# A change to a kernel

A Trainium2 kernel in raw Bass. Each change is traced through the code before it is run; then its result is given, and at the end why.

## The inputs

From the reference program:

~~~python
D_MODEL = 1024
BATCH = 1
SEQ = 512
DEPTH = 2
N_MIXERS = 2
N_NSA_LAYERS = (DEPTH + 1) // 2
N_RG_LAYERS = DEPTH // 2
EPS = 1e-6
NSA_HEADS = 16
NSA_GROUPS = 4
NSA_HPG = NSA_HEADS // NSA_GROUPS
HEAD_DIM = 64
CMP_STRIDE = 16
CMP_BLOCK = 2 * CMP_STRIDE
CMP_HIDDEN = 256
SEL_BLOCK = 64
SEL_TOP_N = 8
WINDOW = 512
Q_BLOCK = 128
N_BRANCH = 3
Q_DIM = NSA_HEADS * HEAD_DIM
KV_DIM = NSA_GROUPS * HEAD_DIM
NSA_IN = Q_DIM + 6 * KV_DIM + N_BRANCH * NSA_HEADS
RNN_WIDTH = 1408
RNN_BLOCKS = 16
RNN_BLOCK_W = RNN_WIDTH // RNN_BLOCKS
CONV_WIDTH = 4
RG_C = 8.0
FFN_HIDDEN = ((8 * D_MODEL // 3 + 255) // 256) * 256
N_ATTN_LAYERS = (DEPTH + 1) // 2
N_RWKV_LAYERS = DEPTH // 2
DA_HEADS = 8
DA_HEAD_DIM = D_MODEL // (2 * DA_HEADS)
DA_QBLOCK = 128
RMS_EPS = 1e-5
RW_HEAD = 64
RW_HEADS = D_MODEL // RW_HEAD
RW_DECAY_LORA = max(32, int(round(1.8 * D_MODEL ** 0.5 / 32)) * 32)
RW_AAA_LORA = max(32, int(round(1.8 * D_MODEL ** 0.5 / 32)) * 32)
RW_GN_EPS = 64e-5
def setup_inputs(seed=0):
    out = dict(first_inputs(seed))
    for name, value in second_inputs(seed + 1).items():
        if name != "x":
            out[name + "_2"] = value
    return out
def setup_inputs(seed=0):
    import zlib
    import numpy as np
    out = dict(_drawn_inputs(seed))
    spreads = {}
    factors = {'nsa_cmp_pos': 3.14,
     'nsa_q_gain': 5.862,
     'nsa_k_gain': 5.378,
     'rg_b_a': 8.0,
     'rg_b_x': 8.0,
     'attn_subln_g_2': 6.655,
     'rw_w1_2': 8.0,
     'rw_w2_2': 8.0,
     'rw_a0_2': 5.053,
     'rw_k_k_2': 7.627,
     'rw_k_a_2': 5.778,
     'rw_lnx_g_2': 21.73,
     'rw_lnx_b_2': 25.229,
     'moe_rg_b_2': 4.776,
     'moe_re_b_2': 6.945}
    for name, (base, spread) in spreads.items():
        noise = np.random.default_rng([zlib.crc32(name.encode()), seed]).standard_normal(out[name].shape)
        drawn = base * np.exp(spread * noise) if base else spread * noise
        out[name] = __import__('jax').numpy.asarray(drawn.astype(out[name].dtype))
    for name, factor in factors.items():
        out[name] = (out[name] * factor).astype(out[name].dtype)
    return out
~~~

## The kernel

This version passes the check below. Parts that the changes do not touch are left out, as marked.

~~~python
import math
from contextlib import ExitStack
import concourse.bass as bass
from concourse import mybir
F32 = mybir.dt.float32
F32R = mybir.dt.float32r
BF16 = mybir.dt.bfloat16
I32 = mybir.dt.int32
U32 = mybir.dt.uint32
P = 128
SEQ = 512
D = 1024
KD = D // P
TC = SEQ // P
# ... lines 15 to 28 left out
        self.eng, self.sem, self.n, self.base = eng, sem, 0, None
# ... lines 30 to 62 left out
class EarlyWeights:
    def __init__(self, B, name, st, kt, cols, loads, tile=None, head=0, second=False, side="left"):
        self.B, self.head = B, head
# ... lines 66 to 73 left out
        if head:
            self.hi = st.enter_context(B.nc.sbuf_tensor(name + "_h0", [P, head, cols], F32R, side=side))
            self.lo = st.enter_context(B.nc.sbuf_tensor(name + "_l0", [P, head, cols], F32R, side=side))
# ... lines 77 to 89 left out
def dense(B, name, n, tiles, kt, kp, width, loads, x, act_body=None, dve_body=None, unrolled=False, xhi=None, xlo=None, is_split=False, pool_body=None, dve_head=None, norm=None, early=None, sp_tail=None, slots=None, coming=None):
# ... lines 91 to 101 left out
        ps = st.enter_context(nc.psum_tensor(name + "_ps", [P, 2 * tiles, SEQ], F32))
# ... lines 103 to 268 left out
class RmsModulate:
    def __init__(self, B, name, st, gain, layer, part, scaled, rstd, summed_early=False):
        nc = B.nc
        self.summed_early = summed_early
        self.B, self.gain, self.layer, self.part, self.t, self.rstd = B, gain, layer, part, scaled, rstd
        self.coef = st.enter_context(nc.sbuf_tensor(name + "_coef", [P, KD], F32))
        self.ps = st.enter_context(nc.psum_tensor(name + "_ps", [P, SEQ], F32))
        self.act_squared, self.dve_squared = B.sem(name + "_act_squared"), B.sem(name + "_dve_squared")
        self.summed, self.rooted, self.coef_ready, self.inverted, self.spreaded, self.scaled = (B.sem(f"{name}_{s}") for s in (
            "summed", "rooted", "coef_ready", "inverted", "spreaded", "scaled"))
# ... lines 279 to 281 left out
        B = self.B
# ... lines 283 to 285 left out
        B = self.B
# ... lines 287 to 289 left out
        B = self.B
# ... lines 291 to 301 left out
        B = self.B
# ... lines 303 to 305 left out
        B = self.B
# ... lines 307 to 309 left out
        B, ALU = self.B, self.B.ALU
        B.nc.vector.scalar_tensor_tensor(out=self.coef[:], in0=B.modT[:, self.layer, self.part + 1], scalar=1.0,
                                         in1=B.cols(self.gain, self.layer * KD, KD), op0=ALU.add, op1=ALU.mult).then_inc(self.coef_ready, 1)
# ... lines 313 to 318 left out
    def scale(self, dve, k):
        B, ALU = self.B, self.B.ALU
        B.nc.vector.scalar_tensor_tensor(out=self.t[:, k], in0=B.xT[:, k], scalar=self.coef[:, k:k + 1], in1=self.ps[:],
                                         op0=ALU.mult, op1=ALU.mult).then_inc(self.scaled, 1)
    def remainder(self, k, xlo, xhi):
        B, ALU = self.B, self.B.ALU
        return B.nc.vector.scalar_tensor_tensor(out=xlo, in0=self.t[:, k], scalar=B.modT[:, self.layer, self.part, k:k + 1],
                                                in1=xhi.bitcast(F32), op0=ALU.add, op1=ALU.subtract)
def constants(B, norm, early):
    nc, A = B.nc, B.A
    ACT, ALU = B.ACT, B.ALU
    with ExitStack() as st:
        ps = st.enter_context(nc.psum_tensor("c_ps", [P, 7, 512], F32))
# ... lines 332 to 340 left out
        B.cmp_mask = st.enter_context(nc.sbuf_tensor("c_cmp_mask", [P, TC, 32], F32))
        B.router_loaded = nc.alloc_semaphore("router_loaded")
        B.y_dram = nc.dram_tensor("expert_rows", (ROOM * BLK, D), F32, kind="Internal").ap()
        pool_chain, turned, taken, masks_zero = B.sem("c_pool_chain"), B.sem("c_turned"), B.sem("c_taken"), B.sem("c_masks_zero")
        block = st.enter_context(nc.Block())
        B.vec = {}
        dmas = []
        for tile, rows in enumerate(B.vector_rows):
# ... lines 349 to 460 left out
def add_mixed(B, layer, part, tiles=2):
# ... lines 462 to 468 left out
def ffn(B, layer, next_weights=None):
# ... lines 470 to 473 left out
    with ExitStack() as st:
        with ExitStack() as s2:
            normed = s2.enter_context(nc.sbuf_tensor(f"ffn{layer}_normed", [P, KD, SEQ], F32))
            rstd = s2.enter_context(nc.sbuf_tensor(f"ffn{layer}_rstd", [P, SEQ], F32))
# ... lines 478 to 484 left out
        with ExitStack() as s2:
# ... lines 486 to 488 left out
            gated = s2.enter_context(nc.sbuf_tensor(f"ffn{layer}_silu", [P, 2, SEQ], F32))
# ... lines 490 to 509 left out
def nsa(B):
# ... lines 511 to 522 left out
    with ExitStack() as st:
# ... lines 524 to 552 left out
        with ExitStack() as s2:
# ... lines 554 to 556 left out
            rstd = s2.enter_context(nc.sbuf_tensor("cp_rstd", [24, SEQ], F32))
# ... lines 558 to 568 left out
            def rows(v, s):
# ... lines 570 to 585 left out
            turned, v_taken, squared, summed, rooted, root_inverted, q_scaled, inverted = (B.sem("cp_" + s) for s in (
# ... lines 587 to 590 left out
            spread, scaled, heads_ready, r_hi = (B.sem("cp_" + s) for s in ("spread", "scaled", "heads_ready", "r_hi"))
# ... lines 592 to 710 left out
            def _(dve):
# ... lines 712 to 726 left out
                def scale(u):
# ... lines 728 to 774 left out
def nsa_attention(B, projT, kz, kcz, vnat, vcz, gates, ohi, olo, early):
    nc, A, ACT, ALU = B.nc, B.A, B.ACT, B.ALU
    X = mybir.AxisListType.X
# ... lines 778 to 782 left out
    with ExitStack() as st:
# ... lines 784 to 798 left out
        scored, maxed, exped, inverted, normed, turned = (B.sem("na_" + s) for s in ("scored", "maxed", "exped", "inverted", "normed", "turned"))
# ... lines 800 to 964 left out
        def _(act):
            def exps(v):
# ... lines 967 to 970 left out
                for h in range(2):
                    nc.scalar.activation(prob[:, v % 2, h, 0:(i + 1) * P], psS[:, v % 2, h, 0:(i + 1) * P], ACT.Exp,
                                         bias=negm[:, v % 2, h:h + 1], accum_out=sums[:, v % 2, h:h + 1]).then_inc(exped, 1)
# ... lines 974 to 1015 left out
def rg_lru(B):
# ... lines 1017 to 1021 left out
    with ExitStack() as st:
# ... lines 1023 to 1096 left out
        with ExitStack() as s2:
# ... lines 1098 to 1112 left out
            products, decayed, squared, widened, rooted, scanned, y_ready, y_split = (B.sem("rga_" + s) for s in (
# ... lines 1114 to 1250 left out
ALPHA = (2 * 2) ** 0.25
# ... lines 1252 to 1268 left out
def diff_attention(B, early_in, right):
# ... lines 1270 to 1273 left out
    N = KD * TC
    LAST = TC - 1
    with ExitStack() as st:
# ... lines 1277 to 1280 left out
        with ExitStack() as s2:
# ... lines 1282 to 1296 left out
            scored, maxed, exped, combined, turned, taken, valued, o_taken, squared, v_turned, v_taken = (B.sem("da_" + x) for x in (
                "scored", "maxed", "exped", "combined", "turned", "taken", "valued", "o_taken", "squared", "v_turned", "v_taken"))
            summed, varied, rooted, scaled, o_turned, hi_taken, lo_taken, lam_prod, lam_summed, lam_exp, chain_sem = (B.sem("da_" + x) for x in (
                "summed", "varied", "rooted", "scaled", "o_turned", "hi_taken", "lo_taken", "lam_prod", "lam_summed", "lam_exp", "chain"))
# ... lines 1301 to 1315 left out
            def _(pe):
                def scores(v):
# ... lines 1318 to 1320 left out
                    for c in range(2):
                        h = slice(c * HD, (c + 1) * HD)
# ... lines 1323 to 1353 left out
                def turn_out(n):
                    pe.wait_ge(scaled, n + 1)
# ... lines 1356 to 1366 left out
                for u in range(N):
                    n, i = u // TC, u % TC
                    if u + 2 < N:
# ... lines 1370 to 1377 left out
                value(N - 1)
# ... lines 1379 to 1381 left out
            def _(act):
                def exps(v):
# ... lines 1384 to 1386 left out
                    for c in range(2):
                        nc.scalar.activation(prob[:, v % 2, c, 0:keys(v)], psS[:, v % 2, c, 0:keys(v)], ACT.Exp,
                                             bias=negm[:, v % 2, c:c + 1], accum_out=sums[:, c, v:v + 1]).then_inc(exped, 1)
                def take_values(n):
# ... lines 1391 to 1393 left out
                    nc.scalar.activation(vnat[:, n % 2], psV[:], ACT.Copy).then_inc(v_taken, 1)
                def square(n):
                    act.wait_ge(o_taken, n + 1)
                    if n:
                        act.wait_ge(summed, n)
                    nc.scalar.activation(sq[:], onat[:, n], ACT.Square).then_inc(squared, 1)
                def root(half):
                    act.wait_ge(varied, half + 1)
                    part = slice(16 * half, 16 * half + 16)
                    nc.scalar.activation(ssq[:, part], ssq[:, part], ACT.Sqrt, scale=1.0 / P, bias=B.eps_ln[:, 0:1]).then_inc(rooted, 1)
                def take_out(n):
                    act.wait_ge(o_turned, n + 1)
                    nc.scalar.activation(ohi[:, n], psV[:].rearrange("p i q -> p (i q)"), ACT.Copy, scale=gain).then_inc(hi_taken, 1)
# ... lines 1407 to 1410 left out
                for u in range(N):
                    n, i = u // TC, u % TC
                    if u + 1 < N:
# ... lines 1414 to 1417 left out
                    nc.scalar.activation(diffT[:, u % 2, 0:keys(u)], psT[:, u % 2, 0:keys(u)], ACT.Copy).then_inc(taken, 1)
# ... lines 1419 to 1432 left out
            def _(dve):
# ... lines 1434 to 1449 left out
                def sum_squares(n):
                    dve.wait_ge(squared, n + 1)
                    nc.vector.tensor_reduce(ssq[:, TC * n:TC * (n + 1)], sq[:], mybir.AxisListType.X, ALU.add).then_inc(summed, 1)
                def variances(half):
                    part = slice(16 * half, 16 * half + 16)
                    dve.wait_ge(summed, 4 * (half + 1))
# ... lines 1456 to 1458 left out
                def factors(half):
                    part = slice(16 * half, 16 * half + 16)
                    dve.wait_ge(rooted, half + 1)
                    chain.link(nc.vector.reciprocal(ssq[:, part], ssq[:, part]))
                    chain.link(nc.vector.scalar_tensor_tensor(out=lead[:, part], in0=lead[:, part], scalar=1.0 - LAMBDA_INIT, in1=ssq[:, part], op0=ALU.mult, op1=ALU.mult))
                def scale(n):
                    f = lead[:, TC * n:TC * (n + 1)].unsqueeze(2).broadcast_to([P, TC, P])
                    nc.vector.tensor_tensor(onat[:, n], onat[:, n], f, ALU.mult).then_inc(scaled, 1)
# ... lines 1467 to 1477 left out
                for u in range(N):
                    n, i = u // TC, u % TC
                    combine(u)
                    if u + 2 < N:
# ... lines 1482 to 1490 left out
                    if i == 2 and n >= 4:
                        scale(n - 4)
# ... lines 1493 to 1499 left out
                for n in range(4, KD):
                    scale(n)
# ... lines 1502 to 1506 left out
GROUPS, EPG = 4, 8
EXPERTS = GROUPS * EPG
HID = D // 2
BLK = 32
# ... lines 1511 to 1514 left out
def norm_moe(B, layer, gain, bias, mixer=None):
    nc, A, ACT, ALU = B.nc, B.A, B.ACT, B.ALU
    N = f"moe{layer}_"
    X = mybir.AxisListType.X
    y_dram = B.y_dram
    KH = HID // P
    with ExitStack() as st:
        sb = lambda s, name, shape, dt=F32: s.enter_context(nc.sbuf_tensor(N + name, shape, dt))
# ... lines 1523 to 1526 left out
        with ExitStack() as s2:
# ... lines 1528 to 1534 left out
            before = sb(s2, "before", [P, P])
# ... lines 1536 to 1553 left out
            rows_of = lambda c: B.xT[:, :, c * P:(c + 1) * P]
            sq = (room[:, 0, 0:SEQ], room[:, 1, 0:SEQ])
            mean, rstd = room[:, 2, 0:P], room[:, 2, P:2 * P]
            ps = s2.enter_context(nc.psum_tensor(N + "ps", [P, 8, 512], F32))
# ... lines 1558 to 1562 left out
            summed, mean_taken, averaged, centred, squared, varied, rooted, inverted, spreaded = (B.sem(N + s) for s in (
                "summed", "mean_taken", "averaged", "centred", "squared", "varied", "rooted", "inverted", "spreaded"))
            scaled, normed, logits_summed, logits_taken = (B.sem(N + s) for s in ("scaled", "normed", "logits_summed", "logits_taken"))
            x_turned, x_taken, logits_done, chain_sem, pool_chain = (B.sem(N + s) for s in ("x_turned", "x_taken", "logits_done", "chain", "pool_chain"))
            g_shifted, g_exped, e_shifted, e_exped, picked, ranked = (B.sem(N + s) for s in ("g_shifted", "g_exped", "e_shifted", "e_exped", "picked", "ranked"))
            cur_ready, hot_compared, hot_ready, x_gathered, plan_ready = (B.sem(N + s) for s in ("cur_ready", "hot_compared", "hot_ready", "x_gathered", "plan_ready"))
            loaded = [B.sem(f"{N}loaded{u}") for u in range(UNITS)]
            keyed, rank_summed, placed, begin_summed, order_ready, plan_summed = (B.sem(N + s) for s in (
                "keyed", "rank_summed", "placed", "begin_summed", "order_ready", "plan_summed"))
            y_stored = [B.sem(f"{N}y_stored{s}") for s in range(2)]
            gu_done = [B.sem(f"{N}gu_done{a}") for a in range(2)]
            all_stored = B.sem(N + "all_stored")
            x_ready, silu_done, h_made, h_ready, down_done, y_taken = (B.sem(N + s) for s in (
# ... lines 1576 to 1597 left out
            def _(sp):
                w_gu, w_down = A["moe_w_gu_2"], A["moe_w_down_2"]
                def load(u, e):
                    part = u % PARTS
                    if part == 2:
                        place = ring[:, u % UNITS].rearrange("p (a m) n -> p a (m n)", a=2)
                        rows = w_down[layer][bass.ds(e, 1)].rearrange("o (a p m) n -> p (o a) (m n)", a=2, p=P)
                    else:
                        place = ring[:, u % UNITS].rearrange("p k n -> p (k n)")
                        rows = w_gu[layer][bass.ds(e, 1), part * HID:(part + 1) * HID].rearrange("o (p k) n -> p (o k n)", p=P)
                    sp.dma_start(place, rows).then_inc(loaded[u % UNITS], 16)
# ... lines 1609 to 1630 left out
            def _(pe):
                for k in range(KD):
                    last = sum_by_chunk(B, psM, B.xT[:, k], k)
                last.then_inc(summed, 1)
                pe.wait_ge(mean_taken, 1)
                spread_chunks(B, psM, mean).then_inc(averaged, 1)
                for k in range(KD):
                    pe.wait_ge(squared, k + 1)
                    sum_by_chunk(B, psV, sq[k % 2], k).then_inc(varied, 1)
                pe.wait_ge(inverted, 1)
                spread_chunks(B, psV, rstd).then_inc(spreaded, 1)
# ... lines 1642 to 1644 left out
                for k in range(KD):
                    pe.wait_ge(normed, k + 1)
                    for q in range(2):
                        last = nc.tensor.matmul(psLT[q], B.wr[:, layer, k], B.xT[:, k, q * 256:(q + 1) * 256], start=False, stop=(k == KD - 1))
                last.then_inc(logits_summed, 1)
                def turn_rows(u):
# ... lines 1651 to 1653 left out
                    for k in range(4):
                        last = nc.tensor.transpose(ps[:, 4 + u % 4, k * P:(k + 1) * P], B.xT[:, 4 * q + k, c * P:(c + 1) * P], B.ident[:])
# ... lines 1656 to 1659 left out
                for c in range(TC):
                    rows = slice(HD * (c // 2), HD * (c // 2) + GROUPS + EXPERTS)
                    last = nc.tensor.transpose(psL[c // 2][:, c % 2, 0:36], LT[rows, (c % 2) * P:(c % 2 + 1) * P], B.ident[rows, rows])
# ... lines 1663 to 1723 left out
            def _(act):
                act.wait_ge(summed, 1)
                nc.scalar.activation(mean, psM[:, 0:P], ACT.Copy).then_inc(mean_taken, 1)
                for k in range(KD):
# ... lines 1728 to 1730 left out
                    nc.scalar.activation(sq[k % 2], B.xT[:, k], ACT.Square).then_inc(squared, 1)
                act.wait_ge(varied, KD)
                nc.scalar.activation(rstd, psV[:, 0:P], ACT.Sqrt, bias=B.eps_ln[:, 0:1]).then_inc(rooted, 1)
                for k in range(KD):
                    act.wait_ge(scaled, k + 1)
                    nc.scalar.activation(B.xT[:, k], B.xT[:, k], ACT.Identity, bias=B.cols(bias, layer * KD + k, 1),
                                         scale=B.cols(gain, layer * KD + k, 1)).then_inc(normed, 1)
                act.wait_ge(logits_summed, 1)
                for q in range(2):
                    nc.scalar.activation(LT[q * HD:q * HD + GROUPS + EXPERTS], psLT[q], ACT.Copy).then_inc(logits_taken, 1)
                for u in range(2 * TC):
                    c, q = u // 2, u % 2
                    act.wait_ge(x_turned, u + 1)
                    nc.scalar.activation(rows_of(c)[:, 4 * q:4 * q + 4].rearrange("p g (k i) -> p g k i", k=KH),
                                         ps[:, 4 + u % 4].rearrange("p (g i k) -> p g k i", g=4, k=KH), ACT.Copy).then_inc(x_taken, 1)
# ... lines 1746 to 1749 left out
                def gate_and_store(b, s, j):
# ... lines 1751 to 1756 left out
                    nc.scalar.activation(y[:, s], psY, ACT.Copy).then_inc(y_taken, 1)
                    act.wait_ge(y_taken, b + 2)
                    for q in range(4):
                        rows = y_dram[:, q * 256:(q + 1) * 256].rearrange("(b t) n -> t b n", t=BLK)[:, bass.ds(b, 1)].rearrange("t o n -> t (o n)")
                        act.dma_start(rows, y[q * BLK:(q + 1) * BLK, s]).then_inc(y_stored[s], 16)
# ... lines 1762 to 1767 left out
            def _(dve):
# ... lines 1769 to 1773 left out
                for k in range(KD):
                    V.tensor_tensor(B.xT[:, k], B.xT[:, k], psM, ALU.subtract).then_inc(centred, 1)
# ... lines 1776 to 1781 left out
                dve.wait_ge(rooted, 1)
                V.reciprocal(rstd, rstd).then_inc(inverted, 1)
                dve.wait_ge(spreaded, 1)
                dve.wait_ge(centred, KD)
                for k in range(KD):
                    V.tensor_tensor(B.xT[:, k], B.xT[:, k], psV, ALU.mult).then_inc(scaled, 1)
# ... lines 1788 to 1819 left out
                head, some = slice(0, EXPERTS), slice(FIXED, EXPERTS)
# ... lines 1821 to 1859 left out
                    V.transpose(scratch[:, 0:KD * BLK], psX).then_inc(x_ready, 1)
                turn_x(0)
                make_hot(1)
                link(V.tensor_copy(dest[:].rearrange("p k c -> p (k c)"), destf[:]))
                dve.wait_ge(g_exped, 1)
                link(V.tensor_reduce(g1[:, 7], g4[:, 1], X, ALU.add))
                link(V.reciprocal(g1[:, 7], g1[:, 7]))
                dve.wait_ge(e_exped, 1)
                link(V.tensor_scalar(g1[:, 8], g1[:, 6], 1.0, None, ALU.add))
                link(V.reciprocal(g1[:, 8], g1[:, 8]))
                link(V.tensor_tensor(gate[:, 0], g1[:, 7], g1[:, 8], ALU.mult))
                link(V.tensor_tensor(gate[:, 1], gate[:, 0], g1[:, 6], ALU.mult))
                def gate_and_turn(b, s, j):
                    for a in range(2):
                        dve.wait_ge(silu_done, b * 2 + a + 1)
                        V.tensor_tensor(h[:, a].rearrange("p (m i) -> p i m", m=2), gated[:, a].rearrange("p (i m) -> p i m", m=2),
                                        psGU[:, a, HD:P].rearrange("p (i m) -> p i m", m=2), ALU.mult).then_inc(h_made, 1)
                        dve.wait_ge(h_made, b * 2 + a + 1)
                        V.transpose(hT[:, a * HD:(a + 1) * HD], h[:, a]).then_inc(h_ready, 1)
                    turn_x(b + 1)
                    make_hot(b + 2)
                each_pair(dve, gate_and_turn)
        if layer:
            combine_and_store(B, N, y_dram, dest, gate)
            return
        B.recycle()
        mixer(B, dest, gate)
def combine_and_store(B, N, y_dram, dest, gate):
    nc, ACT, ALU = B.nc, B.ACT, B.ALU
    with ExitStack() as st:
        sb = lambda name, shape: st.enter_context(nc.sbuf_tensor(N + "e_" + name, shape, F32))
        yg, sq, done = sb("yg", [P, 2, TC, D]), sb("sq", [P, D]), sb("done", [P, TC, D])
        gain, bias = sb("gain", [P, D]), sb("bias", [P, D])
        scaled_ident, gate_diag = sb("scaled_ident", [P, P]), sb("gate_diag", [P, TC, P])
# ... lines 1894 to 1901 stand in the diff
        def _(pool):
            for c in range(TC):
# ... lines 1904 to 1927 stand in the diff
                for h in range(2):
                    cols = slice(h * SEQ, (h + 1) * SEQ)
                    last = nc.tensor.matmul(ps[:, c, cols], gate_diag[:, c], yg[:, 0, c, cols], start=False, stop=True)
                last.then_inc(weighed, 1)
            pe.wait_ge(ident_ready, 1)
            scaled_rows(0)
            for c in range(1, TC):
                scaled_rows(c)
                first_rows(c - 1)
            first_rows(TC - 1)
# ... lines 1938 to 1949 stand in the diff
            for c in range(TC):
                nc.vector.tensor_scalar(gate_diag[:, c], B.ident[:], one(gate[:, 0], c), None, ALU.mult).then_inc(diag_ready, 1)
            def join(c):
                dve.wait_ge(weighed, c + 1)
                dve.wait_ge(got[1][c], 16)
                nc.vector.scalar_tensor_tensor(out=yg[:, 1, c], in0=yg[:, 1, c], scalar=one(gate[:, 1], c), in1=ps[:, c], op0=ALU.mult, op1=ALU.add,
                                               accum_out=one(total, c)).then_inc(summed, 1)
                dve.wait_ge(summed, c + 1)
                nc.vector.tensor_scalar(one(less, c), one(total, c), -1.0 / D, None, ALU.mult).then_inc(centre_ready, 1)
            def gained_rows(c):
                dve.wait_ge(centre_ready, c + 1)
                nc.vector.scalar_tensor_tensor(out=done[:, c], in0=yg[:, 1, c], scalar=one(less, c), in1=gain[:], op0=ALU.add, op1=ALU.mult).then_inc(gained, 1)
# ... lines 1962 to 1967 stand in the diff
                for h in range(parts):
                    cols = slice(h * n, (h + 1) * n)
                    nc.vector.scalar_tensor_tensor(out=done[:, c, cols], in0=done[:, c, cols], scalar=one(rstd, c), in1=bias[:, cols], op0=ALU.mult, op1=ALU.add).then_inc(finished, 1)
            dve.wait_ge(rows_loaded, 32)
            join(0)
            for c in range(TC):
                gained_rows(c)
                if c < TC - 1:
                    join(c + 1)
                finish(c, 2 if c == TC - 1 else 1)
CH = 64
NCH = SEQ // CH
DECAY = math.exp(-0.5)
def rwkv_operands(B, dest, gate, AR, K, Bt, Vn, bonus, scale, l_dram, xt_dram, x_dram):
    nc, A, ACT, ALU = B.nc, B.A, B.ACT, B.ALU
    At, R, S = AR[:, 0], AR[:, 1], AR[:, 1]
    KEY, REC, VAL = 0, 1, 2
    MU = {"a": 4, "w": 3, KEY: 1, REC: 0, VAL: 2}
    WHICH = {KEY: 1, REC: 0, VAL: 2}
    STEPS = 3 * KD
    FLAT = 32 * 32 + 32
    ORDER = (KEY, "a", "w", REC, VAL)
    with ExitStack() as st:
        sb = lambda s, name, shape, dt=F32: s.enter_context(nc.sbuf_tensor("ro_" + name, shape, dt))
        xx = Vn[:].rearrange("p u c d -> p u (c d)")
        late = sb(st, "late", [P, 16 * SEQ])
        part = lambda at, n: late[:, at * SEQ:(at + n) * SEQ]
        ring = part(0, 3).rearrange("p (q n) -> p q n", q=3)
        sq, t = (part(at, 2).rearrange("p (q n) -> p q n", q=2) for at in (3, 5))
        keep = part(7, 1)
        d, e = (part(at, 4).rearrange("p (a b n) -> p a b n", a=2, b=2) for at in (8, 12))
        a1, w1 = (part(at, 1).rearrange("p (k n) -> p k n", k=KD) for at in (7, 8))
        a2, w2 = part(9, 2)[0:64], part(11, 2)[0:64]
        hid_a, hid_w = part(13, 1)[0:64], part(14, 1)[0:64]
# ... lines 2002 to 2012 left out
        ps = st.enter_context(nc.psum_tensor("ro_ps", [P, 8, SEQ], F32))
# ... lines 2014 to 2022 left out
        keyed, k_taken, squared, summed, rooted, inverted, spread = (B.sem("ro_" + x) for x in (
            "keyed", "k_taken", "squared", "summed", "rooted", "inverted", "spread"))
        differed, exped, bonused, bonus_summed, bonus_ready, r_taken, b_decayed, finished, decayed = (B.sem("ro_" + x) for x in (
            "differed", "exped", "bonused", "bonus_summed", "bonus_ready", "r_taken", "b_decayed", "finished", "decayed"))
# ... lines 2027 to 2030 left out
        PQ = KD // 2
        lower, upper = slice(0, HD), slice(HD, P)
# ... lines 2033 to 2037 left out
        total, less, spare, root, rstd, shift = (sb(st, "ln_" + x, [P, TC]) for x in ("total", "less", "spare", "root", "rstd", "shift"))
        got = [[B.sem(f"ro_ln_got{k}{c}") for c in range(TC)] for k in range(2)]
        x_taken, weighed, joined, centre_ready, row_squared, row_rooted, row_inverted, shift_ready, scaled, scaled_rest, turned, normed = (
            B.sem("ro_ln_" + x) for x in ("x_taken", "weighed", "joined", "centre_ready", "squared", "rooted", "inverted",
                                          "shift_ready", "scaled", "scaled_rest", "turned", "normed"))
        one = lambda T, c: T[:, c:c + 1]
        at = lambda c: slice(c * P, (c + 1) * P)
# ... lines 2045 to 2047 left out
        def _(sp):
            for s in range(STEPS):
# ... lines 2050 to 2066 left out
                if s == 2 * KD + 5:
                    sp.wait_ge(l_stored[0], 16)
                    sp.wait_ge(finished, KD)
# ... lines 2070 to 2081 left out
        def _(pe):
# ... lines 2083 to 2095 left out
            def sum_squares(u):
                pe.wait_ge(squared, u + 1)
                nc.tensor.matmul(psN, B.half_in[:, u, 0:16], sq[:, u % 2], start=(u == 0), stop=(u == KD - 1)).then_inc(summed, 1)
            def spread_norm(u):
                pe.wait_ge(inverted, 1)
                if u >= 2:
                    pe.wait_ge(finished, u - 1)
# ... lines 2103 to 2112 left out
            def turn_values(u):
# ... lines 2114 to 2116 left out
                for c in range(NCH):
                    for h in range(2):
                        half = slice(h * HD, (h + 1) * HD)
                        last = nc.tensor.matmul(psV[half, u % 2, c], V[:, u % 2, c * CH:(c + 1) * CH], B.ident[:, half], start=True, stop=True)
                last.then_inc(v_turned, 1)
            def chunk_products(g, j):
                jj = 4 * g + j
                pe.wait_ge(finished, KD)
# ... lines 2125 to 2129 left out
                for q in range(2):
                    ch = slice((2 * j + q) * CH, (2 * j + q + 1) * CH)
                    for m in range(PQ):
                        for h, rows in enumerate((lower, upper)):
                            at = (q * PQ + m) * CH
                            last = nc.tensor.matmul(ps[rows, 2 + 2 * (jj % 2) + h, at:at + CH], At[rows, PQ * g + m, ch], Bt[rows, PQ * g + m, ch], start=True, stop=True)
# ... lines 2136 to 2155 left out
            for c in range(TC):
                pe.wait_ge(scaled, c + 1)
# ... lines 2158 to 2192 left out
        def _(act):
            def row_root(c):
                act.wait_ge(centre_ready, c + 1)
                if c:
                    act.wait_ge(row_squared, c)
                nc.scalar.activation(away, yg[:, 0, c], ACT.Square, bias=one(less, c), accum_out=one(spare, c)).then_inc(row_squared, 1)
                act.wait_ge(row_squared, c + 1)
                nc.scalar.activation(one(root, c), one(spare, c), ACT.Sqrt, scale=1.0 / D, bias=B.eps_ln[:, 0:1]).then_inc(row_rooted, 1)
            def scale_row(c, n):
                act.wait_ge(shift_ready, c + 1)
                nc.scalar.activation(yg[:, 0, c, 0:n], yg[:, 0, c, 0:n], ACT.Identity, scale=one(rstd, c), bias=one(shift, c)).then_inc(scaled, 1)
            def normed_tile(k):
                act.wait_ge(turned, k + 1)
                nc.scalar.activation(B.xT[:, k], ps[:, k], ACT.Identity, bias=B.cols("ln2_b_2", k, 1), scale=B.cols("ln2_g_2", k, 1)).then_inc(normed, 1)
            def split_weights(s):
# ... lines 2208 to 2210 left out
                nc.scalar.activation(whi[:, s % 2], w[:, s % 2], ACT.Copy).then_inc(w_hi_done, 1)
            def split_tile(q, k):
# ... lines 2213 to 2219 left out
                nc.scalar.activation(xhi[:, k], ring[:, n % 3], ACT.Copy).then_inc(x_hi_done, 1)
            def take_outs(u):
                for q, (out, bias) in enumerate(((Bt, "rw_a0_2"), (S, "rw_w0_2"))):
                    act.wait_ge(out_done, 2 * u + q + 1)
                    nc.scalar.activation(out[:, u], psO[:, q], ACT.Sigmoid, bias=B.cols(bias, u, 1)).then_inc(out_taken, 1)
            def exponents(u):
                act.wait_ge(differed, u + 1)
                if u >= 2:
                    act.wait_ge(finished, u - 1)
                    act.wait_ge(decayed, u - 1)
                else:
                    act.wait_ge(summed, KD)
                nc.scalar.activation(e[:, u % 2, 0], d[:, u % 2, 0], ACT.Exp, scale=-DECAY)
                nc.scalar.activation(e[:, u % 2, 1], d[:, u % 2, 0], ACT.Exp, scale=DECAY)
                nc.scalar.activation(e2[:, u % 2], d[:, u % 2, 1], ACT.Exp, scale=-DECAY).then_inc(exped, 1)
            def take_values(u):
                act.wait_ge(v_turned, u + 1)
                nc.scalar.activation(Vn[:, u], psV[:, u % 2], ACT.Copy).then_inc(v_taken, 1)
            nc.scalar.activation(one(root, LAST), B.eps_ln[:, 0:1], ACT.Sqrt)
            for c in range(TC):
                nc.scalar.activation(xrow[:, c].rearrange("p (b i k) -> p b i k", b=KD, k=4), B.xT[:, :, at(c)].rearrange("p b (k i) -> p b i k", k=4), ACT.Copy,
                                     scale=ALPHA).then_inc(x_taken, 1)
# ... lines 2242 to 2257 left out
            nc.scalar.activation(hid_a[:], psHa, ACT.Copy).then_inc(activated, 1)
            act.wait_ge(ring_read, 2 * KD)
            nc.scalar.activation(hid_w[:], psHw, ACT.Tanh).then_inc(activated, 1)
            for s in range(STEPS):
# ... lines 2262 to 2265 left out
                if q == KEY:
                    take_outs(u)
                    act.wait_ge(keyed, u + 1)
                    if u >= 2:
                        act.wait_ge(summed, u - 1)
                    nc.scalar.activation(sq[:, u % 2], At[:, u], ACT.Square).then_inc(squared, 1)
                if q == REC:
                    if s + 2 < STEPS:
                        split_weights(s + 2)
                    if u == 0:
                        act.wait_ge(summed, KD)
                        nc.scalar.activation(inv[:], psN, ACT.Sqrt, scale=float(HD)).then_inc(rooted, 1)
# ... lines 2278 to 2280 left out
                if q == VAL:
                    if u == 0:
                        act.wait_ge(mid_ready, 1)
                        nc.scalar.activation(mid[:], mid[:], ACT.Exp, scale=-DECAY).then_inc(mid_ready, 1)
                    if u == 1:
                        act.wait_ge(bonus_summed, KD)
                        nc.scalar.activation(kn[:], psK, ACT.Copy, scale=float(HD)).then_inc(bonus_ready, 1)
# ... lines 2288 to 2290 left out
                    nc.scalar.activation(V[:, u % 2], proj[:, s % 2], ACT.Copy).then_inc(v_copied, 1)
                    if u:
                        take_values(u - 1)
                    for g, j in scan_work.get(u, ()):
# ... lines 2295 to 2297 left out
                        nc.scalar.activation(l_place(j)[lower], ps[lower, 2 + 2 * (j % 2)], ACT.Copy).then_inc(l_act, 1)
# ... lines 2299 to 2302 left out
        def _(pool):
# ... lines 2304 to 2307 left out
            for k in range(KD):
                pool.wait_ge(normed, k + 1)
                nc.gpsimd.tensor_scalar(xx[:, k, 0:1], B.xT[:, k, 0:1], -1.0, None, ALU.mult)
                nc.gpsimd.tensor_tensor(xx[:, k, 1:], B.xT[:, k, 0:SEQ - 1], B.xT[:, k, 1:], ALU.subtract).then_inc(shifted, 1)
# ... lines 2312 to 2317 left out
        def _(dve):
# ... lines 2319 to 2322 left out
            def weigh_row(c):
                dve.wait_ge(x_taken, c + 1)
                dve.wait_ge(got[0][c], 16)
                nc.vector.scalar_tensor_tensor(out=yg[:, 0, c], in0=yg[:, 0, c], scalar=one(gate[:, 0], c), in1=xrow[:, c], op0=ALU.mult, op1=ALU.add).then_inc(weighed, 1)
            def join_row(c):
                dve.wait_ge(weighed, c + 1)
                dve.wait_ge(got[1][c], 16)
                nc.vector.scalar_tensor_tensor(out=yg[:, 0, c], in0=yg[:, 1, c], scalar=one(gate[:, 1], c), in1=yg[:, 0, c], op0=ALU.mult, op1=ALU.add,
                                               accum_out=one(total, c)).then_inc(joined, 1)
                dve.wait_ge(joined, c + 1)
                nc.vector.tensor_scalar(one(less, c), one(total, c), -1.0 / D, None, ALU.mult).then_inc(centre_ready, 1)
            def invert_row(c):
                dve.wait_ge(row_rooted, c + 1)
                nc.vector.reciprocal(one(rstd, c), one(root, c)).then_inc(row_inverted, 1)
                dve.wait_ge(row_inverted, c + 1)
                dve.wait_ge(centre_ready, c + 1)
                nc.vector.tensor_tensor(one(shift, c), one(less, c), one(rstd, c), ALU.mult).then_inc(shift_ready, 1)
            def mix(q, k):
# ... lines 2341 to 2345 left out
                nc.vector.scalar_tensor_tensor(out=ring[:, n % 3], in0=xx[:, k], scalar=B.cols("rw_mu_2", which * KD + k, 1), in1=B.xT[:, k],
# ... lines 2347 to 2384 left out
            def finish(u):
# ... lines 2386 to 2389 left out
                nc.vector.scalar_tensor_tensor(out=At[:, u], in0=At[:, u], scalar=-1.0, in1=e2[:, u % 2], op0=ALU.mult, op1=ALU.mult).then_inc(finished, 1)
# ... lines 2391 to 2401 left out
            nc.vector.tensor_scalar(yg[:, 0, LAST, HALF:], yg[:, 0, LAST, HALF:], one(less, LAST), one(rstd, LAST), ALU.add, ALU.mult).then_inc(scaled_rest, 1)
# ... lines 2403 to 2407 left out
            for s in range(STEPS):
# ... lines 2409 to 2419 left out
                if q == REC:
# ... lines 2421 to 2423 left out
                    if u == 0:
                        dve.wait_ge(rooted, 1)
                        link(nc.vector.tensor_scalar(inv[:], inv[:], 1e-12, None, ALU.max))
                        nc.vector.reciprocal(inv[:], inv[:]).then_inc(inverted, 1)
                    else:
                        finish(u - 1)
                if q == VAL and u == 0:
                    nc.vector.memset(scale[:], 1.0).then_inc(mid_ready, 1)
                    finish(KD - 1)
                if q == VAL and u == 1:
                    dve.wait_ge(mid_ready, 2)
                    dve.wait_ge(r_taken, KD)
                    nc.vector.tensor_tensor(scale[:, :, 0:NCH - 1], last_e[:, :, 0:NCH - 1], mid[:, :, 1:NCH], ALU.mult)
# ... lines 2437 to 2452 left out
def rwkv(B, dest, gate):
    nc, A, ACT, ALU = B.nc, B.A, B.ACT, B.ALU
    w_o = A["rw_w_o_2"][0].rearrange("(k p) n -> p k n", p=P)
    with ExitStack() as st:
# ... lines 2457 to 2460 left out
        Bt = sb(st, "B", [P, KD, SEQ])
# ... lines 2462 to 2465 left out
        scale = sb(st, "scale", [P, KD, NCH])
# ... lines 2467 to 2469 left out
        rwkv_operands(B, dest, gate, AR, K, Bt, Vn, bonus, scale, l_dram, xt_dram, x_dram)
# ... lines 2471 to 2474 left out
        wkv(B, AR, K, Bt, Vn, scale, l_dram, xt_dram, x_dram, bonus, mixed_g, tmp, g_w1)
# ... lines 2476 to 2484 left out
def rwkv_result(B, AR, K, Vn, bonus, mixed_g, g_w1, ohi, olo, early):
    nc, A, ACT, ALU = B.nc, B.A, B.ACT, B.ALU
    RP, PQ = 80, KD // 2
# ... lines 2488 to 2490 left out
    with ExitStack() as st:
        sb = lambda name, shape: st.enter_context(nc.sbuf_tensor("rwy_" + name, shape, F32))
        sums, rstd, gain = sb("sums", [P, 2, KD, NCH]), sb("rstd", [P, KD, NCH]), sb("gain", [P, KD, HD])
        sq = sb("sq", [P, 2, NCH, HD])
        w2, hid = sb("w2", [RP, 2, D]), sb("hid", [RP, 2, SEQ])
        ps = st.enter_context(nc.psum_tensor("rwy_ps", [P, 4, SEQ], F32))
        psO = st.enter_context(nc.psum_tensor("rwy_psO", [P, 2, SEQ], F32))
        psH = st.enter_context(nc.psum_tensor("rwy_psH", [RP, 2, SEQ], F32))
        sem = lambda name: B.sem("rwy_" + name)
        w2_loaded, gain_loaded, hidden, activated, produced, gate_taken = sem("w2_loaded"), sem("gain_loaded"), sem("hidden"), sem("activated"), sem("produced"), sem("gate_taken")
        summed, centred, squared, varied, rooted, chain_sem = sem("summed"), sem("centred"), sem("squared"), sem("varied"), sem("rooted"), sem("chain")
        valued, gained, scaled, added, turned, gated, hi_done = sem("valued"), sem("gained"), sem("scaled"), sem("added"), sem("turned"), sem("gated"), sem("hi_done")
# ... lines 2503 to 2511 left out
        def _(pe):
# ... lines 2513 to 2522 left out
            def turn(u):
# ... lines 2524 to 2526 left out
                for c in range(NCH):
                    for e in range(2):
                        h = slice(e * HD, (e + 1) * HD)
# ... lines 2530 to 2539 left out
        def _(act):
            def square(u):
# ... lines 2542 to 2544 left out
                nc.scalar.activation(sq[:, u % 2], y[:, u], ACT.Square).then_inc(squared, 1)
# ... lines 2546 to 2552 left out
            nc.scalar.activation(rstd[:], sums[:, 1], ACT.Sqrt, scale=1.0 / HD, bias=B.eps_gn[:, 0:1]).then_inc(rooted, 1)
            def take_gate(u):
                act.wait_ge(produced, u + 1)
                nc.scalar.activation(gate[:, u], psO[:, u % 2], ACT.Copy).then_inc(gate_taken, 1)
            for u in range(KD + 4):
# ... lines 2558 to 2561 left out
                if u >= 4:
                    act.wait_ge(gated, u - 3)
                    nc.scalar.activation(ohi[:, u - 4], gate[:, u - 4], ACT.Copy).then_inc(hi_done, 1)
# ... lines 2565 to 2610 left out
def load_blocks(B, sp, l_dram, Ls, loaded):
    H = 32
# ... lines 2613 to 2617 left out
def inverses(B, dve, Ls, XTs, Xs, tmp, solve_sem, loaded, solved):
    nc, ALU = B.nc, B.ALU
    tt = nc.vector.tensor_tensor
    H = 32
    FLAT = H * H + H
# ... lines 2623 to 2627 left out
    by = lambda T, w: T[:].rearrange("p (b x) -> p b x", x=w * H + w)
# ... lines 2629 to 2637 left out
    done = step(nc.vector.memset(XTs[:], 0.0))
    dve.wait_ge(solve_sem, done)
    done = step(nc.vector.memset(XTs[:, 0:FLAT:H + 1], 1.0))
    L8, X8 = block8(Ls), block8(XTs)
    for i in range(1, 8):
        t = tmp[:, i % 2, 0:4 * i * i].rearrange("p (b k j) -> p b k j", b=4, k=i)
        done = multiply(t, X8[:, :, 0:i, 0:i], L8[:, :, i:i + 1, 0:i].broadcast_to([P, 4, i, i]), done)
        done = reduce(X8[:, :, 0:i, i], t, done)
# ... lines 2646 to 2648 left out
    L, X = square(Ls), square(XTs)
# ... lines 2650 to 2662 left out
    for b in range(2):
        lo, hi = slice(16 * b, 16 * b + 8), slice(16 * b + 8, 16 * b + 16)
        done = reduce(X[:, lo, hi], triple(b, 8, 8, 8), got[b])
# ... lines 2666 to 2678 left out
    done = step(nc.vector.tensor_copy(X2.rearrange("p i j -> p j i"), X[:, 16:32, 16:32]))
# ... lines 2680 to 2689 left out
def wkv(B, AR, K, Bt, Vn, scale, l_dram, xt_dram, x_dram, bonus, mixed_g, tmp, g_w1):
    nc, ACT, ALU = B.nc, B.ACT, B.ALU
    A, R = 0, 1
    PQ, N = 4, 2 * NCH
    H = 32
    FLAT = H * H + H
# ... lines 2696 to 2710 left out
        ps = st.enter_context(nc.psum_tensor("wkv_ps", [P, 8, SEQ], F32))
        sem = lambda name: B.sem("wkv_" + name)
# ... lines 2713 to 2938 left out
def build(nc, A, out):
    B = Build()
    B.nc, B.A, B.out = nc, A, out
    B.ACT, B.ALU = mybir.ActivationFunctionType, mybir.AluOpType
    held = []
    def sem(name):
        held.append(nc.alloc_semaphore(name))
        return held[-1]
    B.sem = sem
# ... lines 2948 to 2951 left out
    B.recycle = recycle
    def rows(name, ap, n, width=P):
# ... lines 2954 to 2967 left out
    B.upper_copies = ("nsa_q_gain", "nsa_k_gain")
    B.vector_rows = [t0, t1, t2, t3, [flat("ada_b")]]
    def cols(name, start=0, n=None):
# ... lines 2971 to 2974 left out
    B.cols = cols
    B.gate_col = lambda layer, part, k: B.modT[:, layer, part, bass.ds(k, 1)]
# ... lines 2977 to 2979 left out
        B.xT = sb("xT", [P, KD, SEQ])
        B.ident = sb("ident", [P, P])
        B.ones_d = sb("ones_d", [P, P])
        B.ones_p = sb("ones_p", [P, P])
        B.ones = sb("ones", [P, P])
        B.head_mean = sb("head_mean", [P, P])
        B.causal = sb("causal", [P, P])
        B.ident_b = sb("ident_b", [P, P], BF16)
        B.causal_b = sb("causal_b", [P, P], BF16)
        B.cmp_mask_b = sb("cmp_mask_b", [P, TC, 32], BF16)
        B.half_in = sb("half_in", [P, 12, 24])
        B.half_out = B.ident[0:24, 0:24].rearrange("r (u h) -> r u h", h=2).unsqueeze(3).broadcast_to([24, 12, 2, HD])
        B.vecT = sb("vecT", [P, NV * P])
        B.cond = sb("cond", [P, KD])
        B.modT = sb("modT", [P, 2, 6, KD])
        B.wr = sb("wr", [P, 2, KD, GROUPS + EXPERTS])
        B.br = sb("br", [1, 2, GROUPS + EXPERTS])
        B.eps_rms = sb("eps_rms", [P, 1])
        B.eps_ln = sb("eps_ln", [P, 1])
        B.eps_gn = sb("eps_gn", [P, 1])
# ... lines 3000 to 3030 left out
~~~

## The check

Each version is built for the chip and then run in the instruction-level simulator with its race detector on. The run must end, and the outputs must be finite and agree with the reference within bounds. A version can fail by a data race, a semaphore race, a deadlock, NaN or inf, wrong values, a read of memory that it has not written, or a refusal by the build. The simulator fills memory that was never written with NaN and refuses most reads of bytes that still belong to an earlier tile. The race detector takes semaphore waits and drains, with what follows from them, as order. Queue order serves between TensorE's matmuls and transposes, except in the row-tile case below; on another engine it does not order a compute instruction's write after an earlier compute instruction's read, whatever the distance. It also counts as data races, when nothing orders them, two engines on one PSUM bank and 32-partition quadrant, reads included; two matmuls from different row tiles of one tiling mode into one bank and quadrant; and two Pool instructions in which different Q7 cores both read or both write the same 16 partitions, the cores being counted from each operand's start partition. A wait on an engine's compute instruction covers its earlier compute instructions. Most reads of SBUF or PSUM bytes last written under another tensor's name are refused, padding included.

## Change 1, to the kernel above

~~~diff
--- before.py
+++ after.py
@@ -1894,8 +1894,8 @@
         total, less, spare, root, rstd = (sb(x, [P, TC]) for x in ("total", "less", "spare", "root", "rstd"))
         ps = st.enter_context(nc.psum_tensor(N + "e_ps", [P, TC, D], F32))
         got = [[B.sem(f"{N}e_got{k}{c}") for c in range(TC)] for k in range(2)]
-        rows_loaded, ident_ready, diag_ready, weighed, summed, centre_ready, squared, rooted, inverted, gained, finished, stored = (
-            B.sem(N + "e_" + x) for x in ("rows_loaded", "ident_ready", "diag_ready", "weighed", "summed", "centre_ready", "squared", "rooted", "inverted", "gained", "finished", "stored"))
+        rows_loaded, ident_ready, diag_ready, weighed, summed, centre_ready, squared, rooted, inverted, gained, scaled, biased, x_ordered, finished, stored = (
+            B.sem(N + "e_" + x) for x in ("rows_loaded", "ident_ready", "diag_ready", "weighed", "summed", "centre_ready", "squared", "rooted", "inverted", "gained", "scaled", "biased", "x_ordered", "finished", "stored"))
         block = st.enter_context(nc.Block())
         one = lambda T, c: T[:, c:c + 1]
         @block.gpsimd
@@ -1904,24 +1904,27 @@
                 for k in range(2):
                     nc.gpsimd.indirect_dma_start(out=yg[:, k, c], out_offset=None, in_=y_dram,
                                                  in_offset=bass.IndirectOffsetOnAxis(ap=dest[:, k, c:c + 1].bitcast(U32), axis=0)).then_inc(got[k][c], 16)
+            for c in range(TC - 1):
+                pool.wait_ge(scaled, c + 1)
+                nc.gpsimd.tensor_tensor(done[:, c], done[:, c], bias[:], ALU.add).then_inc(biased, 1)
         @block.sync
         def _(sp):
             for T, name in ((gain, "ln2_g_2"), (bias, "ln2_b_2")):
                 sp.dma_start(T[:], B.A[name][1:2, :].broadcast_to([P, D])).then_inc(rows_loaded, 16)
             for c in range(TC - 1):
-                sp.wait_ge(finished, c + 1)
+                sp.wait_ge(biased, c + 1)
                 sp.dma_start(B.out[0, c * P:(c + 1) * P, :], done[:, c]).then_inc(stored, 16)
             for h in range(2):
-                sp.wait_ge(finished, TC + h)
+                sp.wait_ge(finished, h + 1)
                 sp.dma_start(B.out[0, SEQ - P:SEQ, h * SEQ:(h + 1) * SEQ], done[:, TC - 1, h * SEQ:(h + 1) * SEQ]).then_inc(stored, 16)
             sp.wait_ge(stored, 16 * (TC + 1))
         @block.tensor
         def _(pe):
             def scaled_rows(c):
-                rows = B.xT[:, :, c * P:(c + 1) * P].rearrange("p b (k i) -> p b i k", k=4)
+                pe.wait_ge(x_ordered, c + 1)
                 for h in range(2):
-                    nc.tensor.matmul(ps[:, c, h * SEQ:(h + 1) * SEQ].rearrange("p (b i k) -> p b i k", b=4, k=4), scaled_ident[:], rows[:, 4 * h:4 * h + 4],
-                                     start=True, stop=False)
+                    cols = slice(h * SEQ, (h + 1) * SEQ)
+                    nc.tensor.matmul(ps[:, c, cols], scaled_ident[:], done[:, c, cols], start=True, stop=False)
             def first_rows(c):
                 pe.wait_ge(diag_ready, c + 1)
                 pe.wait_ge(got[0][c], 16)
@@ -1938,12 +1941,19 @@
         @block.scalar
         def _(act):
             for c in range(TC):
+                nc.scalar.activation(done[:, c].rearrange("p (b i k) -> p b i k", b=KD, k=4), B.xT[:, :, c * P:(c + 1) * P].rearrange("p b (k i) -> p b i k", k=4),
+                                     ACT.Copy).then_inc(x_ordered, 1)
+            for c in range(TC):
                 act.wait_ge(centre_ready, c + 1)
                 if c:
                     act.wait_ge(squared, c)
                 nc.scalar.activation(sq[:], yg[:, 1, c], ACT.Square, bias=one(less, c), accum_out=one(spare, c)).then_inc(squared, 1)
                 act.wait_ge(squared, c + 1)
                 nc.scalar.activation(one(root, c), one(spare, c), ACT.Sqrt, scale=1.0 / D, bias=B.eps_ln[:, 0:1]).then_inc(rooted, 1)
+                if c < TC - 1:
+                    act.wait_ge(inverted, c + 1)
+                    act.wait_ge(gained, c + 1)
+                    nc.scalar.activation(done[:, c], done[:, c], ACT.Copy, scale=one(rstd, c)).then_inc(scaled, 1)
         @block.vector
         def _(dve):
             nc.vector.tensor_scalar(scaled_ident[:], B.ident[:], ALPHA, None, ALU.mult).then_inc(ident_ready, 1)
@@ -1962,6 +1972,8 @@
             def finish(c, parts):
                 dve.wait_ge(rooted, c + 1)
                 nc.vector.reciprocal(one(rstd, c), one(root, c)).then_inc(inverted, 1)
+                if c < TC - 1:
+                    return
                 dve.wait_ge(inverted, c + 1)
                 dve.wait_ge(gained, c + 1)
                 n = D // parts
~~~

### Trace

1. The diff, hunk by hunk.
 - Semaphores: `scaled`, `biased` and `x_ordered` are added under `N + "e_"`.
 - Pool: three adds, `done[:, c] += bias`, for c = 0..2, each after `scaled`, each incrementing `biased`.
 - SP: stores 0..2 wait on `biased`; the two half stores of chunk 3 wait for `finished` 1 and 2 instead of 4 and 5.
 - PE: `scaled_rows(c)` waits on `x_ordered` and reads contiguous `done[:, c]` instead of a strided view of `B.xT`. Banks 2c and 2c+1 stay.
 - ACT: four reordering copies of `B.xT` into `done`, then, for c < 3, an in-place multiply of `done[:, c]` by `rstd`.
 - DVE: `finish(c)` returns after the reciprocal for c < 3.

2. Names and counts. The tuple holds rows_loaded, ident_ready, diag_ready, weighed, summed, centre_ready, squared, rooted, inverted, gained, scaled, biased, x_ordered, finished, stored: 15 targets, and the string tuple has the same 15 in the same order. `norm_moe` holds `N + "scaled"`, but the new one is `moe1_e_scaled`, and no printed `e_` name of `norm_moe` (`e_shifted`, `e_exped`) matches it. Three more semaphores are held; what is held by then depends on left-out lines of `recycle`, so the total cannot be formed. No SBUF or PSUM tensor is added.

3. Does the ACT copy give the same order as the old matmul? D = 1024 with b = 8, k = 4 gives i = 32. The old matmul wrote PSUM position (b, i, k) from `B.xT` position b, k*32+i. The new copy writes `done` position b*128 + i*4 + k from `B.xT` position b, k*32+i, and the new matmul copies column to column. For b=0, i=1, k=2: `done` column 6 comes from `B.xT` column 66, as before. Each half h covers columns 512h to 512h+511, that is b = 4h..4h+3, matching the removed `rows[:, 4 * h:4 * h + 4]`. ALPHA still comes through `scaled_ident`, and `ACT.Copy` here has no scale, so it is applied once. Both tensors are F32. The values match.

4. Are the operands of that copy legal? Partitions come from dim 0 on both sides, followed by three free dims. `rwkv_operands` already issues this form into `xrow[:, c]`, with the same rearranges. The matmul output is 512 fp32 columns, one bank, within the limit in the Trainium skill's PSUM page. `start=True` for each h falls in its own bank, so clearing the written bits of one leaves the other's group whole.

5. Is `B.xT` settled when ACT reads it first? Its last printed writes are ACT's own `x_taken` copies in `norm_moe`, an earlier block. A new `nc.Block()` begins here. The removed read sat on PE in this block behind only `ident_ready`, which DVE's first instruction of this block raises, and the block boundary ordered it after ACT's writes. The new read stands behind that same boundary and on the writing engine as well. Nothing in this block writes `B.xT`.

6. Trips of PE. `pe.wait_ge(ident_ready, 1)`; `scaled_rows(0)` needs `x_ordered` 1; c=1: `x_ordered` 2, then `first_rows(0)` raises `weighed` to 1; c=2 needs 3, `weighed` 2; c=3 needs 4, `weighed` 3; the last call gives 4. ACT's four copies are its first four instructions with no wait in front, so `x_ordered` reaches 4 regardless of the others. Only ACT increments it, once per copy.

7. Could DVE overwrite `done[:, c]` while PE still reads it as matmul input? `gained_rows(c)` writes it. Before it, `join(c)` did `dve.wait_ge(weighed, c + 1)`: join(0) precedes gained_rows(0), and join(c+1) precedes gained_rows(c+1). `last.then_inc(weighed, 1)` is on a matmul after both matmuls of `scaled_rows(c)`; matmuls complete in order per the Trainium skill's TensorE page, and a wait on it covers the earlier ones. The same chain puts ACT's copy before DVE's overwrite. Closed for c = 0, 1, 2 and 3.

8. Does the new ACT wait on `inverted` close a cycle? Trip c=0: ACT waits `centre_ready` 1 (join(0)), squares, roots, `rooted` = 1, then waits for `inverted` 1 and `gained` 1. DVE does join(0), gained_rows(0), join(1), finish(0). join(1) needs `weighed` 2, hence `scaled_rows(2)` and `x_ordered` 3, already issued, and `got` DMAs, issued by Pool before its adds. Neither depends on ACT's loop. finish(0) needs `rooted` 1, already raised. Then `inverted` = 1 and ACT goes on. c=1: ACT needs `centre_ready` 2, given in join(1); DVE does gained_rows(1), join(2), finish(1) with `rooted` 2. c=2: join(3) needs `weighed` 4, which PE raises without ACT's loop. c=3: ACT only squares and roots; DVE finish(3) needs `rooted` 4. No cycle.

9. ACT's in-place multiply. It reads `done[:, c]` from DVE after `gained` c+1 and `one(rstd, c)` after `inverted` c+1; both increments come from DVE, once per c and in order. Column c of `rstd` is written once. For c < 3 DVE no longer touches `done[:, c]` after `gained_rows(c)`. A [P,1] scale operand is a form the ScalarE page allows. `ACT.Copy` with an operand named `gain` as scale stands in `take_out`, but what that `gain` is lies in left-out lines; the Trainium skill does not say that Copy excludes a pointer scale. A small doubt about the builder remains.

10. Pool's adds. `pool.wait_ge(scaled, c + 1)` orders ACT's write before the read. Who orders the load of `bias`? DVE runs `dve.wait_ge(rows_loaded, 32)`, the full count of both DMAs, before join(0); then gained, then ACT, then `scaled`, so Pool follows through waits. The operands are all SBUF, F32, from partition 0, so each Q7 core keeps its own 16 partitions; the three adds write different columns of `done`. The concurrent DVE use of the shared port costs time only. In-place same-index addition reads each element before it is replaced.

11. Stores. SP for c = 0..2 waits `biased` c+1, raised by Pool's add on that chunk. For chunk 3, `finished` is now incremented only by finish(3, 2): 1 after columns 0..511, 2 after 512..1023; SP waits `h + 1`. The counts agree. `stored` totals 3 + 2 = 5 DMAs = 80, and the final wait is 16 * (4 + 1) = 80. No later write touches the columns being stored.

12. DVE's last trip. After the reciprocal, `inverted` reaches 4, and DVE waits `inverted` 4 and `gained` 4 before reading `rstd` and `done`. The early return removes no wait that a later DVE instruction needs: gained_rows(c+1) waits `centre_ready` itself, and join(c+1) waits `weighed`, `got` and `summed`. Does ACT's `root` write for c meet DVE's read? `rooted` c+1 covers it, and each column is used once.

13. PSUM. DVE's join(c) reads banks 2c and 2c+1 after `weighed` c+1, while PE's later matmuls go to higher banks. ACT never touches `ps` here. The arithmetic of the result is (gained * rstd) + bias with one intermediate fp32 store, within rounding of the old form.

14. Weighing. The riskiest new access is the reuse of `done[:, c]` as PE's operand and then as DVE's output; `dve.wait_ge(weighed, c + 1)` in `join(c)` closes it. What remains is the pointer scale on Copy and the unseen semaphore total. The forecast is a pass.

Verdict before the run: it passes the check (chance of passing: 90 in 100).

### Result

The version passed the check. It also gave the right result on a Trainium2 chip.

## Why change 1 passed

A near version failed with a semaphore race:

~~~text
SemaphoreRace: DVE (I-29455) increments semaphore 208:moe1_e_finished from 3 to 4 and is not ordered after SP (I-29342)'s wait for it >= 1, which can be met by Pool (I-29332) (incremented it to 1) and also by this update: on hardware the wait may pass after either.
~~~

From that version to this one (the hunks that bear on the fault; 2 others are left out):

~~~diff
--- before.py
+++ after.py
@@ -1895,6 +1895,6 @@
         ps = st.enter_context(nc.psum_tensor(N + "e_ps", [P, TC, D], F32))
         got = [[B.sem(f"{N}e_got{k}{c}") for c in range(TC)] for k in range(2)]
-        rows_loaded, ident_ready, diag_ready, weighed, summed, centre_ready, squared, rooted, inverted, gained, scaled, finished, stored = (
-            B.sem(N + "e_" + x) for x in ("rows_loaded", "ident_ready", "diag_ready", "weighed", "summed", "centre_ready", "squared", "rooted", "inverted", "gained", "scaled", "finished", "stored"))
+        rows_loaded, ident_ready, diag_ready, weighed, summed, centre_ready, squared, rooted, inverted, gained, scaled, biased, x_ordered, finished, stored = (
+            B.sem(N + "e_" + x) for x in ("rows_loaded", "ident_ready", "diag_ready", "weighed", "summed", "centre_ready", "squared", "rooted", "inverted", "gained", "scaled", "biased", "x_ordered", "finished", "stored"))
         block = st.enter_context(nc.Block())
         one = lambda T, c: T[:, c:c + 1]
@@ -1907,5 +1907,5 @@
             for c in range(TC - 1):
                 pool.wait_ge(scaled, c + 1)
-                nc.gpsimd.tensor_tensor(done[:, c], done[:, c], bias[:], ALU.add).then_inc(finished, 1)
+                nc.gpsimd.tensor_tensor(done[:, c], done[:, c], bias[:], ALU.add).then_inc(biased, 1)
         @block.sync
         def _(sp):
@@ -1913,8 +1913,8 @@
                 sp.dma_start(T[:], B.A[name][1:2, :].broadcast_to([P, D])).then_inc(rows_loaded, 16)
             for c in range(TC - 1):
-                sp.wait_ge(finished, c + 1)
+                sp.wait_ge(biased, c + 1)
                 sp.dma_start(B.out[0, c * P:(c + 1) * P, :], done[:, c]).then_inc(stored, 16)
             for h in range(2):
-                sp.wait_ge(finished, TC + h)
+                sp.wait_ge(finished, h + 1)
                 sp.dma_start(B.out[0, SEQ - P:SEQ, h * SEQ:(h + 1) * SEQ], done[:, TC - 1, h * SEQ:(h + 1) * SEQ]).then_inc(stored, 16)
             sp.wait_ge(stored, 16 * (TC + 1))
~~~

The easiest place to break is the count that tells SP a chunk of `done` is complete, since Pool now completes chunks 0 to 2 and DVE chunk 3. This version gives each engine its own semaphore: Pool's add ends in `.then_inc(biased, 1)`, met by `sp.wait_ge(biased, c + 1)`, and only DVE's `finish(3, 2)` raises `finished`, met by `sp.wait_ge(finished, h + 1)`.

The near version let both raise `finished`. Its message names DVE's increment from 3 to 4 against SP's wait for >= 1, which Pool (I-29332) met. In `finish(3, 2)` DVE waits for `rooted`, `inverted` and `gained`, raised by ACT and DVE; no wait there follows a Pool add or SP's wait. DVE's two increments could therefore stand in for Pool's, and SP could store `done[:, 0]` before its bias is added (not run on a chip). The rule is the message's: a wait that can be met by another update, ordered neither after the wait nor after the increments it counted, is a race.

The PE and ACT hunks also differ, but touch neither increment. Their reuse of `done` is safe because `dve.wait_ge(weighed, c + 1)` in `join(c)` precedes `gained_rows(c)`, and `weighed` is raised by a matmul after both reads of `done[:, c]`.

The trace in hindsight. The forecast was right. Step 11 decided it: it found that `finished` is raised only by `finish(3, 2)` and that `biased` comes from Pool, although step 14 ranked the reuse of `done[:, c]` as riskier. Step 3 is false in one number: "`done` column 6 comes from `B.xT` column 66". With b=0, i=1, k=2 the source is 2*32+1 = 65; the mapping formula and its conclusion stand. Step 9's doubt about a pointer scale on `ACT.Copy` is settled by the build and the run. Step 2's doubt about the semaphore total, which rested on left-out lines, is settled too, as the kernel built and ran.

To carry over. When a change moves the last write of some chunks to another engine, check that no wait of a third engine can be met by either engine's increments when these have no order between them; matching totals are not enough.
